# A change to a kernel

A Trainium2 kernel in raw Bass for eight cores. Each change is traced through the code before it is run; then its result is given, and at the end why.

## The inputs

From the reference program:

~~~python
D_MODEL = 1024
BATCH = 8
SEQ = 2048
DEPTH = 2
DEC_BATCH = 128
DEC_SEQ = 1
N_EVEN = (DEPTH + 1) // 2
N_ODD = DEPTH // 2
GLA_HEADS = 4
GLA_DK = D_MODEL // 2 // GLA_HEADS
GLA_DV = D_MODEL // GLA_HEADS
GLA_QK_WIDTH = GLA_HEADS * GLA_DK
GLA_V_WIDTH = GLA_HEADS * GLA_DV
GATE_RANK = 16
GATE_TEMP = 16.0
GLA_CHUNK = 64
SCONV_WIDTH = D_MODEL
SCONV_K = 3
CCONV_WIDTH = D_MODEL
CCONV_K = 31
RMS_EPS = 1e-6
LN_EPS = 1e-5
EVEN_SPLITS = (GLA_QK_WIDTH, GLA_QK_WIDTH, GLA_V_WIDTH, GLA_V_WIDTH, GATE_RANK,
               SCONV_WIDTH, SCONV_WIDTH, SCONV_WIDTH, SCONV_WIDTH)
EVEN_PROJ = sum(EVEN_SPLITS)
EVEN_MIX_WIDTH = GLA_V_WIDTH + SCONV_WIDTH
def setup_inputs(seed: int = 0) -> dict:
    key = jax.random.key(seed)
    ks = jax.random.split(key, 24)
    def nrm(k, shape, s):
        return jax.random.normal(k, shape, jnp.float32) * s
    return {
        'x_prompt': nrm(ks[0], (BATCH, SEQ, D_MODEL), 1.0),
        'x_sample': nrm(ks[1], (DEC_BATCH, DEC_SEQ, D_MODEL), 1.0),
        'state_gla': nrm(ks[2], (N_EVEN, DEC_BATCH, GLA_HEADS, GLA_DK, GLA_DV), 1.0),
        'state_sconv': nrm(ks[3], (N_EVEN, DEC_BATCH, SCONV_K - 1, SCONV_WIDTH), 1.0),
        'state_cconv': nrm(ks[4], (N_ODD, DEC_BATCH, CCONV_K - 1, CCONV_WIDTH), 0.5),
        'norm_g': 1.0 + nrm(ks[5], (DEPTH, D_MODEL), 0.02),
        'w_in_a': nrm(ks[6], (N_EVEN, D_MODEL, EVEN_PROJ), D_MODEL ** -0.5),
        'w_gate_up': nrm(ks[7], (N_EVEN, GATE_RANK, GLA_QK_WIDTH), GATE_RANK ** -0.5),
        'b_gate_up': nrm(ks[8], (N_EVEN, GLA_QK_WIDTH), 0.1),
        'gla_norm_g': 1.0 + nrm(ks[9], (N_EVEN, GLA_DV), 0.02),
        'w_sconv': nrm(ks[10], (N_EVEN, SCONV_K, SCONV_WIDTH), SCONV_K ** -0.5),
        'w_out_a': nrm(ks[11], (N_EVEN, EVEN_MIX_WIDTH, D_MODEL), EVEN_MIX_WIDTH ** -0.5),
        'w_in_c': nrm(ks[12], (N_ODD, D_MODEL, 3 * CCONV_WIDTH), D_MODEL ** -0.5),
        'b_in_c': nrm(ks[13], (N_ODD, 3 * CCONV_WIDTH), 0.02),
        'w_dwconv': nrm(ks[14], (N_ODD, CCONV_K, CCONV_WIDTH), CCONV_K ** -0.5),
        'b_dwconv': nrm(ks[15], (N_ODD, CCONV_WIDTH), 0.02),
        'ln_g': 1.0 + nrm(ks[16], (N_ODD, CCONV_WIDTH), 0.02),
        'ln_b': nrm(ks[17], (N_ODD, CCONV_WIDTH), 0.02),
        'w_out_c': nrm(ks[18], (N_ODD, CCONV_WIDTH, D_MODEL), CCONV_WIDTH ** -0.5),
        'b_out_c': nrm(ks[19], (N_ODD, D_MODEL), 0.02),
        'final_norm_g': 1.0 + nrm(ks[20], (D_MODEL,), 0.02),
    }
~~~

## The kernel

This version passes the check below. Parts that the changes do not touch are left out, as marked.

~~~python
import numpy as np
import ml_dtypes
from contextlib import ExitStack
import concourse.bass as bass
import concourse.mybir as mybir
from concourse.bass_utils import run_bass_kernel_spmd
F32 = mybir.dt.float32
BF16 = mybir.dt.bfloat16
AF = mybir.ActivationFunctionType
ALU = mybir.AluOpType
RMS_EPS = 1e-6
LN_EPS = 1e-5
NCORES = 8
NS = 16
TOK = 2048
# ... lines 16 to 35 left out
SMALLS = [("g0T", [128, 8]), ("g1T", [128, 8]), ("glaT", [128, 8]), ("wsT", [128, 8, 3]), ("wdT", [128, 8, 31]),
          ("bdw", [128, 8]), ("bdwg", [128, 32]), ("lng", [128, 8]), ("lnb", [128, 8]), ("binc", [128, 24])]
XTILES = [[0, 1, 2, 3], [4, 5, 6], [7, 8, 9], [10, 11, 12], [13, 14, 15, 16]]
class PsumUses:
    def __init__(self):
        self.count = [0] * 8
        self.of = {}
    def take(self, key, b):
        self.count[b] += 1
        self.of[key] = (b, self.count[b])
def build_nc():
    nc = bass.Bass("TRN2", target_bir_lowering=False)
    pe, dve, act, pool, sp = nc.tensor, nc.vector, nc.scalar, nc.gpsimd, nc.sync
    es = ExitStack()
    D = {}
    for name, shape, dt in IN_SPECS:
        D[name] = nc.dram_tensor(name, shape, dt, kind="ExternalInput").ap()
    for name, shape, dt in OUT_SPECS:
        D[name] = nc.dram_tensor(name, shape, dt, kind="ExternalOutput").ap()
    x1d = nc.dram_tensor("x1d", [TOK + NS, 1024], F32, kind="Internal").ap()
    ud = nc.dram_tensor("ud", [8, 128, 4, 512], BF16, kind="Internal").ap()
    yd = nc.dram_tensor("yd", [128, 8, 4, 512], F32, kind="Internal").ap()
    sems = {}
    def S(name):
        if name not in sems:
            sems[name] = es.enter_context(nc.semaphore(name))
        return sems[name]
    def sb(name, shape, dt, stack=None):
        return (stack or es).enter_context(nc.sbuf_tensor("sb_" + name, list(shape), dt))
# ... lines 65 to 76 left out
    Wab = [rr[:, c * 1024:(c + 1) * 1024].bitcast(BF16).rearrange("p (k g n) -> p k g n", k=8, g=2) for c in range(8)]
    Wz = rr[:, 8 * 1024:12 * 1024].bitcast(BF16).rearrange("p (c k n) -> p c k n", c=8, k=8)
    Woc = rr[:, 12 * 1024:16 * 1024].bitcast(BF16).rearrange("p (k n) -> p k n", k=8)
    fgbc = rr[:, 16 * 1024:17 * 1024]
    xo = [rr[:, i * 1024:(i + 1) * 1024] for i in range(8)]
# ... lines 82 to 90 left out
    sm = {nm: sb("c_" + nm, shp, F32) for nm, shp in SMALLS}
# ... lines 92 to 94 left out
    ssq2 = sb("ssq2", [128, 20], F32)
# ... lines 96 to 103 left out
    hT = sb("hT", [128, 8, TOK + NS], BF16)
# ... lines 105 to 160 left out
    qkp = xn1[:NS, :].bitcast(F32)
# ... lines 162 to 164 left out
    boutb = sb("boutb", [1, 1024], BF16, esC)
    row = sb("row", [128, 4, 128], F32, esC)
# ... lines 167 to 169 left out
    ysw = sb("ysw", [128, 8, 16], F32, esC)
    yss2 = sb("yss2", [128, 8, 2, 16], BF16, esC)
    ycTs = sb("ycTs", [128, 8, 16], BF16, esC)
    szs = sb("szs", [128, 8, 16], F32, esC)
# ... lines 174 to 177 left out
    scct = sb("scct", [128, 8, 16, 30], F32, esC1)
    ystage = [sb("ystage%d" % i, [128, 4, 512], F32, esC1) for i in range(2)]
# ... lines 180 to 182 left out
    X = [sb("X%d" % i, [128, 4, 520], BF16, esC1) for i in range(2)]
    uc = [sb("uc%d" % i, [128, 4, 512], BF16, esC1) for i in range(2)]
    sg = [sb("sg%d" % i, [128, 416], F32, esC1) for i in range(2)]
    esC1.close()
    esC2 = ExitStack()
    szc = [sb("szc%d" % i, [128, 512], F32, esC2) for i in range(8)]
    ycT = [sb("ycT%d" % i, [128, 8, 512], BF16, esC2) for i in range(2)]
# ... lines 190 to 200 stand in the diff
    n8 = [0]
    def r8(key):
        U.take(key, n8[0] % 8)
        n8[0] += 1
    def p1_steps():
        for b in range(5):
# ... lines 207 to 224 left out
    def r5(key):
        U.take(key, n5[0] % 5)
# ... lines 227 to 230 left out
    for t in range(16):
# ... lines 232 to 242 left out
        if t == 0:
            U.take("ob", 7)
# ... lines 245 to 251 left out
        U.take(("o0", t), 5)
        U.take(("o1", t), 6)
# ... lines 254 to 261 left out
        r5(("g0", t))
# ... lines 263 to 265 left out
        if t == 9:
            r5(("g0", 16))
            r5(("g1", 16))
# ... lines 269 to 274 left out
        r5(("g1", t))
# ... lines 276 to 281 left out
    for st in range(9):
        for b in range(5):
            if st == 0 and b == 0:
                U.take(("h1", 14), 4)
            if st == 0 and b == 2:
                U.take(("h1", 15), 5)
            if st < 8:
                U.take(("ca", st, b), 2 * ((5 * st + b) % 2))
                U.take(("cg", st, b), 2 * ((5 * st + b) % 2) + 1)
            if st > 0 and b < 4:
                U.take(("cy", 4 * st - 4 + b), 4 + b % 2)
    U.take("st0", 6)
    U.take("st1", 7)
    nz = [0]
# ... lines 296 to 324 stand in the diff
    full = [S("bank%d_full" % b) for b in range(8)]
    read = [S("bank%d_read" % b) for b in range(8)]
    def bk(key):
        return banks[U.of[key][0]]
    def bkb(key):
        return banks[U.of[key][0]][:].bitcast(BF16)
    def is_full(key):
        b, n = U.of[key]
        return full[b], n
    def is_read(key):
        b, n = U.of[key]
        return read[b], n
    def is_free(key):
        b, n = U.of[key]
        return read[b], n - 1
    def fills(key):
        return full[U.of[key][0]], 1
    def reads_out(key):
        return read[U.of[key][0]], 1
    def col0(t):
        return TOK if t == 16 else t * 128
    def nt(t):
        return NS if t == 16 else 128
# ... lines 348 to 351 left out
        sp.dma_start(out=xr[t % 3][:nt(t), :], in_=src).then_inc(S("x0_in%d" % (t % 3)), 16)
    def sp_x(t):
        if t >= 2:
            sp.wait_ge(S("x1_row%d" % (t % 2)), 32 * (t // 2))
            sp.wait_ge(S("dve_xn1"), t - 1)
        sp.dma_start(out=xt[t % 2][:], in_=D["x"][t * 128:(t + 1) * 128, :]).then_inc(S("x1_row%d" % (t % 2)), 16)
    def sp_A():
        for t in range(3):
            sp_x0(t)
        sp.dma_start(out=identb[:], in_=D["c_identb"]).then_inc(S("identb_in"), 16)
        for nm, _ in SMALLS:
            sp.dma_start(out=sm[nm][:], in_=D[nm]).then_inc(S("smalls_in"), 16)
        for t in range(3, 17):
            sp_x0(t)
        sp.dma_start(out=identf[:], in_=D["c_identf"]).then_inc(S("consts_in"), 16)
        sp.dma_start(out=trif[:], in_=D["c_trif"]).then_inc(S("consts_in"), 16)
        sp.dma_start(out=eye32[:], in_=D["c_eye32"]).then_inc(S("consts_in"), 16)
        sp.dma_start(out=phase[:], in_=D["c_phase"]).then_inc(S("consts_in"), 16)
        sp.dma_start(out=ssct[:], in_=D["ssct"]).then_inc(S("ssct_in"), 16)
        sp.dma_start(out=D["scs"][:, 0, :], in_=D["ssc"][:, 1, :]).then_inc(S("out_scs"), 16)
# ... lines 372 to 376 left out
        sp.dma_start(out=D["scs"][:, 1, :], in_=usT).then_inc(S("out_scs"), 16)
        sp.wait_ge(*is_read(("up", 0)))
        sp.dma_start(out=D["scp"].rearrange("j (c p) -> (j c) p", p=128), in_=ustT[:]).then_inc(S("out_scs"), 16)
        for t in range(16):
            for n in range(2):
                sp.wait_ge(*is_read(("out%d" % n, t)))
            sp.dma_start(out=x1d[t * 128:(t + 1) * 128, :], in_=xt[t % 2][:]).then_inc(S("x1_row%d" % (t % 2)), 16)
            if t < 14:
                sp_x(t + 2)
        sp.wait_ge(S("act_Sfin"), 4)
        sp.dma_start(out=D["glap"].rearrange("h d v -> d h v"), in_=Sfin).then_inc(S("out_glap"), 16)
    def rows(base, b, p):
        return base[512 * b:512 * (b + 1), :].rearrange("(i p) d -> p i d", p=4)[p]
    def sp_C():
# ... lines 391 to 456 stand in the diff
            sp.wait_ge(S("dve_dd"), 4 * (L - 3) + 4)
        sp.dma_start(out=ybl[L % 3][:].rearrange("k c (p n) -> k (c p) n", p=4),
                     in_=yd[:, 4 * h:4 * h + 4, :, 128 * b:128 * (b + 1)].rearrange("k c p n -> k (c p) n")).then_inc(S("yb_in%d" % (L % 3)), 16)
    def pool_wsc(c):
        if c >= 3:
            for nm in ("hb", "gc", "zb", "gb"):
# ... lines 463 to 468 left out
    def pool_A():
# ... lines 470 to 489 left out
            pool.dma_start(out=D["glas"][j // 2, 2 * (j % 2):2 * (j % 2) + 2].rearrange("h d v -> d h v"), in_=s0b[j % 4]).then_inc(S("s0_dma%d" % (j % 4)), 16)
            if j < 28:
                pool_s0(j + 4)
        pool.wait_ge(S("dve_oms"), 2)
        pool.dma_start(out=x1s, in_=D["xs"]).then_inc(S("xs_row"), 16)
# ... lines 495 to 529 stand in the diff
                pool.wait_ge(*is_read(("cz", b, c)))
                pool.tensor_tensor(out=ycT[b % 2][:, c, :], in0=sl[k % 2][:], in1=szc[c][:], op=ALU.mult).then_inc(S("pool_ycT"), 1)
        for i in range(4):
            pool.wait_ge(S("s0_dma%d" % i), 32 * 8)
    def pe_xT(t):
        n = nt(t)
        pe.wait_ge(S("dve_xn"), t + 1)
        pe.wait_ge(*is_free(("xT", t)))
        tv = bkb(("xT", t))
        for kc in range(8):
            mm = pe.transpose(tv[:, kc * n:(kc + 1) * n], xn0[t % 3][:n, kc * 128:(kc + 1) * 128], identb[:n, :n])
        mm.then_inc(*fills(("xT", t)))
    def pe_piece(c, b):
# ... lines 543 to 548 left out
        for nm, g in (("hb", 0), ("gc", 2), ("zb", 3), ("gb", 1)):
            key = ("P" + nm, c, b)
            pe.wait_ge(*is_free(key))
            for kc in range(8):
                mm = pe.matmul(bk(key)[:, :n], Wsc[c % 3][:, kc, g, :], hT[:, kc, 416 * b:416 * b + n], start=(kc == 0), stop=(kc == 7))
            mm.then_inc(*fills(key))
# ... lines 555 to 561 left out
    def pe_low(t):
# ... lines 563 to 566 left out
        pe.wait_ge(*is_free(("a", t)))
        for kc in range(8):
            mm = pe.matmul(bk(("a", t))[:16, :nt(t)], Wga[:, kc, :], hT[:, kc, col0(t):col0(t) + nt(t)], start=(kc == 0), stop=(kc == 7))
        mm.then_inc(*fills(("a", t)))
    def pe_la(t):
        pe.wait_ge(*is_read(("a", t)))
        pe.wait_ge(*is_free(("la", t)))
        pe.matmul(bk(("la", t))[:nt(t), :], aaug[0:17, :nt(t)], wgu[0:17, :], start=True, stop=True).then_inc(*fills(("la", t)))
    def pe_b(t):
        pe.wait_ge(*is_read(("la", t)))
        pe.wait_ge(*is_free(("b", t)))
        pe.matmul(bk(("b", t))[:], trib16[:], la[:], start=True, stop=True).then_inc(*fills(("b", t)))
        pe.wait_ge(*is_free(("bl", t)))
        for h in range(4):
            mm = pe.matmul(bk(("bl", t))[:, h:h + 1], la[:, h * 128:(h + 1) * 128], neg16[:, 0:1], start=True, stop=True)
        mm.then_inc(*fills(("bl", t)))
    def pe_proj(t, nm):
        if t in (0, 16):
            pe.wait_ge(S("w_in_" + nm[0]), 16)
        pe.wait_ge(*is_free((nm, t)))
        for kc in range(8):
            mm = pe.matmul(bk((nm, t))[:nt(t), :], hT[:, kc, col0(t):col0(t) + nt(t)], WG[nm][:, kc, :], start=(kc == 0), stop=(kc == 7))
        mm.then_inc(*fills((nm, t)))
# ... lines 590 to 639 left out
        for kc in range(8):
# ... lines 641 to 657 left out
        for kc in range(8):
# ... lines 659 to 669 left out
        for kc in range(8):
# ... lines 671 to 718 left out
        for half in range(2):
# ... lines 720 to 791 left out
    def pe_conv(g):
# ... lines 793 to 798 left out
        pe.wait_ge(*is_free(key))
        for m in range(9):
            mm = pe.matmul(bk(key)[:], Wcv[g % 8][:, m, :], X[c % 2][:, g % 4, 8 - m:520 - m], start=(m == 0), stop=(m == 8))
        mm.then_inc(*fills(key))
    def pe_stat(g):
        if g == 0:
            pe.wait_ge(*is_free("st0"))
            pe.wait_ge(*is_free("st1"))
        pe.wait_ge(S("dve_yst"), g + 1)
        pe.wait_ge(*is_read(("cy", g)))
        for i in range(2):
            mm = pe.matmul(bk("st%d" % i)[:], phase[:], yst[g % 2][:, i, :], start=(g == 0), stop=(g == 31))
            if g == 31:
                mm.then_inc(*fills("st%d" % i))
        if g < 31:
            mm.then_inc(S("pe_stat"), 1)
    def pe_z(b, c):
        key = ("cz", b, c)
        if b == 0 and c == 0:
            pe.wait_ge(S("wz_in"), 16 * 8)
        pe.wait_ge(*is_free(key))
        for kc in range(8):
            mm = pe.matmul(bk(key)[:], Wz[:, c, kc, :], hT[:, kc, 512 * b:512 * (b + 1)], start=(kc == 0), stop=(kc == 7))
        mm.then_inc(*fills(key))
    def pe_bc(b):
        if b == 0:
            pe.wait_ge(S("row_in"), 16)
            pe.wait_ge(S("act_rsl"), 1)
            pe.wait_ge(*is_free(("brs", 0)))
            pe.wait_ge(*is_free(("bnm", 0)))
        else:
            pe.wait_ge(S("dve_t2"), 8 * b)
        for key, src in ((("brs", b), rsl), (("bnm", b), nmr)):
            for p in range(4):
                mm = pe.matmul(bk(key)[:, 128 * p:128 * (p + 1)], row[:, p, :], src[:, 128 * b:128 * (b + 1)], start=True, stop=True)
            mm.then_inc(*fills(key))
    def pe_cout(key, lhs, n, ntok):
        pe.wait_ge(*is_free(key))
        pe.matmul(bk(key)[:ntok, :], onesb[0:1, :ntok], boutb[0:1, n * 512:(n + 1) * 512], start=True, stop=False)
        for c in range(8):
            mm = pe.matmul(bk(key)[:ntok, :], lhs[:, c, :], Woc[:, c, n * 512:(n + 1) * 512], start=False, stop=(c == 7))
        mm.then_inc(*fills(key))
    def pe_C():
        for c in range(9):
# ... lines 843 to 847 left out
            if c == 8:
                for i in range(4):
                    pe_z(0, i)
# ... lines 851 to 854 left out
                    pe_stat(g - 1)
        pe.wait_ge(S("dve_yss2"), 2)
        pe.wait_ge(*is_free("sts"))
        for c in range(8):
            mm = pe.matmul(bk("sts")[:, 0:32], onesdiv[:], yss2[:, c].rearrange("p a s -> p (a s)"), start=(c == 0), stop=(c == 7))
# ... lines 860 to 877 stand in the diff
                    pe.wait_ge(S("dve_ufs"), 8)
                    pe.wait_ge(S("dve_ufl"), 8)
                    pe.wait_ge(*is_free(("cT", i)))
# ... lines 881 to 898 stand in the diff
        if t >= 3:
            act.wait_ge(*is_full(("xT", t - 3)))
        act.activation(out=xn0[t % 3][:n, :], in_=xr[t % 3][:n, :], func=AF.Square, accum_out=ssq0[:n, t:t + 1]).then_inc(S("act_xsq"), 1)
        act.wait_ge(S("act_xsq"), t + 1)
        act.activation(out=rstd0[:n, t:t + 1], in_=ssq0[:n, t:t + 1], func=AF.Ln, scale=1.0 / 1024, bias=eps_r[:n, 0:1]).then_inc(S("act_xln"), 1)
        act.wait_ge(S("act_xln"), t + 1)
        act.activation(out=rstd0[:n, t:t + 1], in_=rstd0[:n, t:t + 1], func=AF.Exp, scale=-0.5).then_inc(S("act_xrs"), 1)
    def act_piece(c, b):
# ... lines 907 to 911 left out
        act.copy(out=hbs[k % 2][:, :n], in_=bk(("Phb", c, b))[:, :n]).then_inc(*reads_out(("Phb", c, b)))
        act.wait_ge(*is_full(("Pzb", c, b)))
        act.activation(out=szb[k % 2][:, :n], in_=bk(("Pzb", c, b))[:, :n], func=AF.Silu).then_inc(*reads_out(("Pzb", c, b)))
        act.wait_ge(*is_read(("Pgc", c, b)))
        act.activation(out=tb[k % 2][:, :n], in_=ub[k % 2][:, 2:2 + n], func=AF.Copy, scale=sm["wsT"][:, c, 2:3]).then_inc(S("act_t"), 1)
# ... lines 917 to 940 left out
    def act_v(t, n):
        key = ("v%d" % n, t)
        dst = vS if t == 16 else vbf[t % 2]
        act.wait_ge(*is_full(key))
        act.copy(out=dst[:nt(t), n * 512:(n + 1) * 512], in_=bk(key)[:nt(t), :]).then_inc(*reads_out(key))
# ... lines 946 to 972 left out
    def act_g(t, n):
# ... lines 974 to 978 left out
        dst = sgs[:, n * 512:(n + 1) * 512] if t == 16 else sgh[n][:]
# ... lines 980 to 984 left out
        act.copy(out=snr[:, j % 2, :], in_=s0r[:, j % 4, :]).then_inc(S("act_s0f"), 1)
    def act_x1(t):
        n = nt(t)
        src, jk = (x1s, oms) if t == 16 else (xt[t % 2], xn1)
        no = t if t < 12 else 12 if t == 16 else t + 1
        for half in range(2):
# ... lines 991 to 1000 left out
    def act_P2():
# ... lines 1002 to 1004 left out
        act.activation(out=aS, in_=bk(("la", 16))[:NS, :], func=AF.Exp, scale=-1.0 / 16).then_inc(*reads_out(("la", 16)))
# ... lines 1006 to 1010 left out
        act.copy(out=aT[:].rearrange("p h s -> p (h s)"), in_=bk(("pt", 16))[:, 0:64]).then_inc(*reads_out(("pt", 16)))
        act.wait_ge(*is_full(("pt2", 16)))
        act.copy(out=qT[:].rearrange("p h s -> p (h s)"), in_=bkb(("pt2", 16))[:, 0:64]).then_inc(*reads_out(("pt2", 16)))
# ... lines 1014 to 1017 left out
        for half in range(2):
            act.wait_ge(*is_full(("us", half)))
            act.copy(out=usT[:, half * 512:(half + 1) * 512], in_=bk(("us", half))[:16, :]).then_inc(*reads_out(("us", half)))
        act.wait_ge(*is_full(("up", 0)))
        act.copy(out=ustT[:], in_=bk(("up", 0))[:16, 0:128]).then_inc(*reads_out(("up", 0)))
# ... lines 1023 to 1053 left out
    def act_z(b, c):
        key = ("cz", b, c)
        act.wait_ge(*is_full(key))
        if b == 0 and c == 7:
            act.wait_ge(S("y_out0"), 64 * 4)
        if b > 0:
            act.wait_ge(S("pool_ycT"), 8 * b - 8 + c + 1)
        act.activation(out=szc[c][:].rearrange("k (p n) -> k p n", p=4), in_=bk(key)[:].rearrange("k (n p) -> k p n", p=4), func=AF.Silu,
                       bias=sm["binc"][:, 16 + c:17 + c]).then_inc(*reads_out(key))
    def act_sl(b, c):
        k = 8 * b + c
        act.wait_ge(S("dve_t2"), k + 1)
# ... lines 1066 to 1078 stand in the diff
        act.activation(out=rstd2[:n, q0:q1], in_=rstd2[:n, q0:q1], func=AF.Exp, scale=-0.5).then_inc(S("act_r2"), 1)
    def act_C():
        for c in range(9):
            for b in range(5):
                if c < 8:
                    k = 5 * c + b
                    n = 400 if b == 4 else 416
                    act.wait_ge(*is_full(("cg", c, b)))
                    if k >= 2:
                        act.wait_ge(*is_read(("ca", (k - 2) // 5, (k - 2) % 5)))
                    act.activation(out=sg[k % 2][:, :n], in_=bk(("cg", c, b))[:, :n], func=AF.Sigmoid, bias=sm["binc"][:, 8 + c:9 + c]).then_inc(*reads_out(("cg", c, b)))
            if c == 8:
                for i in range(4):
                    act_z(0, i)
            if c > 0:
                for b in range(4):
                    g = 4 * c - 4 + b
                    act.wait_ge(*is_full(("cy", g)))
                    if b == 0 and c >= 3:
                        act.wait_ge(S("y_out%d" % ((c - 1) % 2)), 64 * ((c - 1) // 2))
                    act.activation(out=ystage[(c - 1) % 2][:, b, :], in_=bk(("cy", g))[:], func=AF.Identity, bias=sm["bdwg"][:, g:g + 1]).then_inc(S("act_yc"), 1)
                    if g >= 2:
                        act.wait_ge(S("pe_stat"), g - 1)
                    act.activation(out=yst[g % 2][:, 1, :], in_=bk(("cy", g))[:], func=AF.Square, bias=sm["bdwg"][:, g:g + 1]).then_inc(*reads_out(("cy", g)))
        act.wait_ge(*is_full("sts"))
        act.activation(out=rsl[:, 512:528], in_=bk("sts")[:, 0:16], func=AF.Square).then_inc(S("act_msq"), 1)
        act.wait_ge(*is_full("st0"))
        act.activation(out=rsl[:, 0:512], in_=bk("st0")[:], func=AF.Square).then_inc(S("act_msq"), 1)
        act.wait_ge(S("dve_var"), 1)
        act.wait_ge(*is_read("st1"))
        act.activation(out=var[:], in_=var[:], func=AF.Ln, bias=eps_l[:, 0:1]).then_inc(S("act_vln"), 1)
        act.wait_ge(S("act_vln"), 1)
# ... lines 1111 to 1141 stand in the diff
        dve.tensor_scalar(out=xn0[t % 3][:n, :], in0=xr[t % 3][:n, :], scalar1=rstd0[:n, t:t + 1], scalar2=None, op0=ALU.mult).then_inc(S("dve_xn"), 1)
    def dve_hT(t):
        n = nt(t)
        dve.wait_ge(*is_full(("xT", t)))
        dve.tensor_tensor(out=hT[:, :, col0(t):col0(t) + n], in0=bkb(("xT", t))[:, 0:8 * n].rearrange("p (k t) -> p k t", k=8),
                          in1=sm["g0T"][:].rearrange("p (k o) -> p k o", o=1).broadcast_to([128, 8, n]), op=ALU.mult).then_inc(*reads_out(("xT", t)))
    def dve_piece(c, b):
# ... lines 1149 to 1156 left out
        dve.tensor_tensor(out=u[:, 2:2 + n], in0=bk(("Pgc", c, b))[:, :n], in1=hbs[k % 2][:, :n], op=ALU.mult).then_inc(*reads_out(("Pgc", c, b)))
# ... lines 1158 to 1168 left out
        dve.scalar_tensor_tensor(out=t[:, :m], in0=u[:, 1:1 + m], scalar=sm["wsT"][:, c, 1:2], in1=t[:, :m], op0=ALU.mult, op1=ALU.add).then_inc(S("dve_tap"), 1)
        dve.wait_ge(S("dve_tap"), 2 * k + 1)
        dve.scalar_tensor_tensor(out=t[:, :m], in0=u[:, 0:m], scalar=sm["wsT"][:, c, 0:1], in1=t[:, :m], op0=ALU.mult, op1=ALU.add).then_inc(S("dve_tap"), 1)
        if b == 4:
            for j in range(2):
                dve.wait_ge(S("dve_taps"), 2 * c + j)
                dve.scalar_tensor_tensor(out=t[:, 384:400], in0=ssct[:, c, j, :], scalar=sm["wsT"][:, c, j:j + 1], in1=t[:, 384:400], op0=ALU.mult, op1=ALU.add).then_inc(S("dve_taps"), 1)
        dve.wait_ge(*is_full(("Pgb", c, b)))
        dve.wait_ge(*is_read(("Pzb", c, b)))
        dve.tensor_tensor(out=z[:, :n], in0=bk(("Pgb", c, b))[:, :n], in1=z[:, :n], op=ALU.mult).then_inc(*reads_out(("Pgb", c, b)))
# ... lines 1179 to 1182 left out
        dve.tensor_tensor(out=yT[:, c, 416 * b:416 * b + n], in0=t[:, :n], in1=z[:, :n], op=ALU.mult).then_inc(S("dve_y"), 1)
# ... lines 1184 to 1243 left out
    def dve_om(t, n, no):
# ... lines 1245 to 1247 left out
        for hh in range(2):
            h = n * 2 + hh
            if t == 16:
                src, sc, gate, dst = osb[:, h * 256:(h + 1) * 256], rss, sgs[:, h * 256:(h + 1) * 256], oms
            else:
                src, sc, gate, dst = bk(("o%d" % n, t))[:, hh * 256:(hh + 1) * 256], rso, sgh[n][:, hh * 256:(hh + 1) * 256], om
            ins = dve.scalar_tensor_tensor(out=dst[:ntok, h * 256:(h + 1) * 256], in0=src, scalar=sc[:ntok, h:h + 1], in1=gate, op0=ALU.mult, op1=ALU.mult)
        ins.then_inc(*((S("dve_oms"), 1) if t == 16 else reads_out(("o%d" % n, t))))
    def dve_omT(t):
        n = nt(t)
        dst = omTs if t == 16 else omTf
        dve.wait_ge(*is_full(("omT", t)))
        dve.tensor_copy(out=dst[:, 0:8 * n], in_=bkb(("omT", t))[:, 0:8 * n]).then_inc(*reads_out(("omT", t)))
    def dve_out(t, n):
# ... lines 1262 to 1265 left out
        dst = (x1s if t == 16 else xt[t % 2])[:ntok, n * 512:(n + 1) * 512]
# ... lines 1267 to 1293 left out
    def dve_P2():
# ... lines 1295 to 1318 left out
        for t in range(16):
# ... lines 1320 to 1365 left out
            no = t if t < 10 else t + 1
# ... lines 1367 to 1379 left out
    def dve_u(c, b):
        k = 5 * c + b
        np_ = 384 if b == 4 else 416
# ... lines 1383 to 1398 left out
    def over_s(v):
        return v.rearrange("p (c o) -> p c o", o=1).broadcast_to([128, 8, 16])
# ... lines 1401 to 1409 left out
    def dve_sum_s():
# ... lines 1411 to 1418 left out
        dve.tensor_copy(out=yss2[:, :, 0, :], in_=yss[:]).then_inc(S("dve_yss2"), 1)
        dve.tensor_tensor(out=yss2[:, :, 1, :], in0=yss[:], in1=yss[:], op=ALU.mult).then_inc(S("dve_yss2"), 1)
    def dve_ln(b, c):
        k = 8 * b + c
        L = 2 * b + c // 4
        if c == 0:
            dve.wait_ge(*is_full(("brs", b)))
            dve.wait_ge(*is_full(("bnm", b)))
        if c % 4 == 0:
            dve.wait_ge(S("yb_in%d" % (L % 3)), 16 * (L // 3 + 1))
        dve.tensor_tensor(out=dd[k % 2][:], in0=ybl[L % 3][:, c % 4, :], in1=bk(("brs", b))[:], op=ALU.mult).then_inc(S("dve_dd"), 1)
        dve.wait_ge(S("dve_dd"), k + 1)
        if k >= 2:
            dve.wait_ge(S("act_sl"), k - 1)
        dve.tensor_tensor(out=t2[k % 2][:], in0=dd[k % 2][:], in1=bk(("bnm", b))[:], op=ALU.add).then_inc(S("dve_t2"), 1)
    def dve_ln_s():
        dve.tensor_tensor(out=ysw[:], in0=yss[:], in1=over_c(rsl[:, 512:528]), op=ALU.mult).then_inc(S("dve_ysw"), 1)
        dve.wait_ge(S("dve_ysw"), 2)
        dve.tensor_tensor(out=ysw[:], in0=ysw[:], in1=over_c(nmr[:, 512:528]), op=ALU.add).then_inc(S("dve_ysw"), 1)
        dve.wait_ge(S("dve_ysw"), 3)
        dve.tensor_tensor(out=ysw[:], in0=ysw[:], in1=over_s(sm["lng"][:]), op=ALU.mult).then_inc(S("dve_ysw"), 1)
        dve.wait_ge(S("dve_ysw"), 4)
        dve.tensor_tensor(out=ysw[:], in0=ysw[:], in1=over_s(sm["lnb"][:]), op=ALU.add).then_inc(S("dve_ysw"), 1)
    def dve_add(b, p, n):
        q = 4 * b + p
        key = ("cout", b, p, n)
        dve.wait_ge(*is_full(key))
        if n == 0:
            dve.wait_ge(S("xo_row%d" % (q % 8)), 32 * (q // 8) + 16)
        half = xo[q % 8][:, n * 512:(n + 1) * 512]
        dve.tensor_tensor(out=half, in0=bk(key)[:], in1=half, op=ALU.add).then_inc(*reads_out(key))
    def dve_fin(q, group):
        dve.wait_ge(S("act_r2"), group)
        t = xo[q % 8]
        dve.scalar_tensor_tensor(out=t, in0=t, scalar=rstd2[:, q:q + 1], in1=fgbc, op0=ALU.mult, op1=ALU.mult).then_inc(S("dve_fin"), 1)
    def dve_C():
        dve.wait_ge(*is_full(("out1", 15)))
        dve.wait_ge(S("xs_row"), 32)
        for i in range(2):
            dve.memset(X[i][:, :, 0:8], 0.0).then_inc(S("dve_pad"), 1)
# ... lines 1459 to 1474 left out
        dve.wait_ge(*is_full("sts"))
        dve.wait_ge(S("act_msq"), 1)
        dve.tensor_tensor(out=var[:, 512:528], in0=bk("sts")[:, 16:32], in1=rsl[:, 512:528], op=ALU.subtract).then_inc(S("dve_var"), 1)
        dve.wait_ge(*is_full("st1"))
        dve.wait_ge(S("act_msq"), 2)
        dve.tensor_tensor(out=var[:, 0:512], in0=bk("st1")[:], in1=rsl[:, 0:512], op=ALU.subtract).then_inc(*reads_out("st1"))
# ... lines 1481 to 1515 stand in the diff
    pool_C()
    pe_P1()
    pe_P2()
    pe_C()
    act_P1()
    act_P2()
# ... lines 1522 to 1527 left out
def _consts():
# ... lines 1529 to 1533 left out
    row = np.zeros((128, 4, 128), dtype=np.float32)
    for p in range(4):
        row[32 * p, p, :] = 1.0
    return {"c_row": row, "c_eye32": eye32, "c_phase": phase, "c_identb": identb, "c_identf": identf, "c_trif": trif}
# ... lines 1538 to 1551 left out
def make_in_maps(inp):
    f = lambda k: np.asarray(inp[k], dtype=np.float32)
    wa, wc = f("w_in_a")[0], f("w_in_c")[0]
    shared = {
# ... lines 1556 to 1558 left out
        "w_ab": _blocks(wc[:, 0:2048], 2), "w_z": _blocks(wc[:, 2048:3072], 1).reshape(8, 128, 8, 128), "w_oc": _km(f("w_out_c")[0]),
# ... lines 1560 to 1608 left out
~~~

## The check

Each version is built for the chip and then run in the instruction-level simulator with its race detector on. The run must end, and the outputs must be finite and agree with the reference within bounds. A version can fail by a data race, a semaphore race, a deadlock, NaN or inf, wrong values, a read of memory that it has not written, or a refusal by the build. The simulator fills memory that was never written with NaN and refuses most reads of bytes that still belong to an earlier tile.

## Change 1, to the kernel above

~~~diff
--- before.py
+++ after.py
@@ -190,11 +190,15 @@
     dd = [sb("dd%d" % i, [128, 512], F32, esC2) for i in range(2)]
     t2 = [sb("t2%d" % i, [128, 512], F32, esC2) for i in range(2)]
     sl = [sb("sl%d" % i, [128, 512], F32, esC2) for i in range(2)]
-    ybl = [sb("ybl%d" % i, [128, 4, 512], F32, esC2) for i in range(3)]
+    ybl2 = sb("ybl2", [128, 4, 512], F32, esC2)
     junk = sb("junk", [128, 1024], BF16, esC2)
+    sb("gap0", [128, 896], F32, esC2)
+    ybl1 = sb("ybl1", [128, 4, 512], F32, esC2)
+    sb("gap1", [128, 32], F32, esC2)
+    ybl = [sb("ybl0", [128, 4, 512], F32, esC2), ybl1, ybl2]
     xos = sb("xos", [16, 1024], F32, esC2)
-    usTc = ycT[1][:16, 0:4, :].rearrange("p c n -> p (c n)").bitcast(F32)
-    ccpb = ycT[1][:30, 4:8, :].rearrange("p c n -> p (c n)").bitcast(F32)
+    usTc = sb("usTc", [16, 1024], F32, esC2)
+    ccpb = sb("ccpb", [30, 1024], F32, esC2)
     esC2.close()
     esC.close()
     U = PsumUses()
@@ -296,29 +300,25 @@
     def rz(key):
         U.take(key, nz[0] % 3)
         nz[0] += 1
-    for c in range(4):
+    for c in range(8):
         rz(("cz", 0, c))
-    rz("sts")
     no = [0]
     def ro(key):
         U.take(key, 3 + no[0] % 3)
         no[0] += 1
-    for b in range(5):
-        if b < 4:
-            for c in range(4 if b == 0 else 0, 8):
-                rz(("cz", b, c))
-        if b == 0:
-            rz("czs")
-        if b < 4:
-            U.take(("brs", b), 6)
-            U.take(("bnm", b), 7)
-        if b == 1:
-            for i in range(4):
-                ro(("cT", i))
-        if b > 0:
-            for p in range(4):
-                for n in range(2):
-                    ro(("cout", b - 1, p, n))
+    ro("sts")
+    ro("czs")
+    for b in range(1, 4):
+        for c in range(8):
+            rz(("cz", b, c))
+    for i in range(4):
+        ro(("cT", i))
+    for b in range(4):
+        U.take(("brs", b), 6)
+        U.take(("bnm", b), 7)
+        for p in range(4):
+            for n in range(2):
+                ro(("cout", b, p, n))
         if b == 1:
             ro(("couts", 0))
             ro(("couts", 1))
@@ -391,66 +391,68 @@
         for n in range(2):
             sp.wait_ge(*is_read(("out%d" % n, 15)))
         sp.dma_start(out=wtap[:], in_=D["wtap"]).then_inc(S("wtap_in"), 16)
-        sp.dma_start(out=row[:], in_=D["c_row"]).then_inc(S("row_in"), 16)
-        sp.dma_start(out=scct[:], in_=D["scct"]).then_inc(S("scct_in"), 16)
-        sp.wait_ge(S("out_glap"), 16)
-        sp.dma_start(out=fgbc, in_=D["fgbc"]).then_inc(S("fg_in"), 16)
-        sp.dma_start(out=D["ccs"][:, 0:29, :], in_=D["scc"][:, 1:30, :]).then_inc(S("out_ccs"), 16)
-        for c in range(9):
-            if c < 8:
-                sp.wait_ge(*is_read(("ca", c, 4)))
-                sp.dma_start(out=ud[c], in_=uc[c % 2][:]).then_inc(S("u_out%d" % (c % 2)), 16)
-                sp.wait_ge(S("u_out%d" % (c % 2)), 16 * (c // 2 + 1))
-                if c >= 2:
-                    sp.wait_ge(*is_full(("cy", 4 * c - 5)))
-                for r in range(4):
-                    sp.dma_start(out=X[c % 2][32 * r:32 * r + 32, :, 8:520], in_=ud[c].rearrange("(g q) r n -> q r g n", g=4)[:, r]).then_inc(S("x_cv%d" % (c % 2)), 16)
+        for c in range(8):
+            sp.wait_ge(*is_read(("ca", c, 4)))
+            sp.dma_start(out=ud[c], in_=uc[c % 2][:]).then_inc(S("u_out%d" % (c % 2)), 16)
+            sp.wait_ge(S("u_out%d" % (c % 2)), 16 * (c // 2 + 1))
+            if c >= 2:
+                sp.wait_ge(*is_full(("cy", 4 * c - 5)))
+            for r in range(4):
+                sp.dma_start(out=X[c % 2][32 * r:32 * r + 32, :, 8:520], in_=ud[c].rearrange("(g q) r n -> q r g n", g=4)[:, r]).then_inc(S("x_cv%d" % (c % 2)), 16)
             if c > 0:
-                sp.wait_ge(*is_read(("cy", 4 * c - 1)))
-                for p in range(4):
-                    sp.dma_start(out=yd.rearrange("(g q) c p n -> q g c p n", g=4)[:, :, c - 1, p, :],
-                                 in_=ystage[(c - 1) % 2][32 * p:32 * p + 32, :, :]).then_inc(S("y_out%d" % ((c - 1) % 2)), 16)
-        sp.wait_ge(*is_full(("cg", 7, 4)))
+                sp_yd(c - 1)
+            if c == 0:
+                sp.dma_start(out=row[:], in_=D["c_row"]).then_inc(S("row_in"), 16)
+                for i in range(2):
+                    sp.wait_ge(S("x1_row%d" % i), 256)
+                sp.wait_ge(S("xs_row"), 32)
+            if c == 1:
+                sp.dma_start(out=scct[:], in_=D["scct"]).then_inc(S("scct_in"), 16)
+            if c == 3:
+                sp.wait_ge(S("out_glap"), 16)
+                sp.dma_start(out=fgbc, in_=D["fgbc"]).then_inc(S("fg_in"), 16)
+            if c == 5:
+                sp.dma_start(out=D["ccs"][:, 0:29, :], in_=D["scc"][:, 1:30, :]).then_inc(S("out_ccs"), 16)
+            sp.wait_ge(*is_full(("cg", c, 4)))
+            sp.dma_start(out=xo[c], in_=rows(x1d, c // 4, c % 4)).then_inc(S("xo_row%d" % c), 16)
         for i in range(2):
-            sp.wait_ge(S("x1_row%d" % i), 256)
-        sp.wait_ge(S("xs_row"), 32)
-        for q in range(8):
-            sp.dma_start(out=xo[q], in_=rows(x1d, q // 4, q % 4)).then_inc(S("xo_row%d" % q), 16)
+            sp.wait_ge(S("u_out%d" % i), 64)
+            sp.wait_ge(S("y_out%d" % i), 64 * 2)
+        sp_y(0)
+        sp.dma_start(out=xos[:], in_=x1d[TOK:TOK + NS, :]).then_inc(S("xos_in"), 16)
+        sp_yd(7)
         for i in range(2):
             sp.wait_ge(S("y_out%d" % i), 64 * 4)
-        sp.wait_ge(S("dve_yss2"), 2)
-        sp_y(0)
-        sp.wait_ge(*is_read("st0"))
-        sp_y(1)
-        sp_y(2)
-        sp.dma_start(out=xos[:], in_=x1d[TOK:TOK + NS, :]).then_inc(S("xos_in"), 16)
-        sp_y(3)
-        sp_y(4)
+        for L in range(1, 5):
+            sp_y(L)
         for i in range(4):
             sp.wait_ge(*is_read(("cT", i)))
-        sp.dma_start(out=D["ccs"][:, 29, :], in_=usTc).then_inc(S("out_ccs"), 16)
-        sp.dma_start(out=D["ccp"], in_=ccpb).then_inc(S("out_ccs"), 16)
-        for L in range(5, 7):
+        sp.dma_start(out=D["ccs"][:, 29, :], in_=usTc[:]).then_inc(S("out_ccs"), 16)
+        sp.dma_start(out=D["ccp"], in_=ccpb[:]).then_inc(S("out_ccs"), 16)
+        for L in range(5, 8):
             sp_y(L)
         for b in range(4):
-            if b == 1:
-                sp_y(7)
             for p in range(4):
                 q = 4 * b + p
                 sp.wait_ge(S("dve_fin"), q + 1)
                 sp.dma_start(out=rows(D["y"], b, p), in_=xo[q % 8]).then_inc(S("xo_row%d" % (q % 8)), 16)
-            if b == 0:
-                sp.wait_ge(S("dve_fins"), 1)
-                sp.dma_start(out=D["ys"], in_=xos[:]).then_inc(S("out_ys"), 16)
             if b < 2:
                 for p in range(4):
                     q = 4 * b + p
                     sp.wait_ge(S("xo_row%d" % q), 32)
                     sp.dma_start(out=xo[q], in_=rows(x1d, b + 2, p)).then_inc(S("xo_row%d" % q), 16)
+            if b == 2:
+                sp.wait_ge(S("dve_fins"), 1)
+                sp.dma_start(out=D["ys"], in_=xos[:]).then_inc(S("out_ys"), 16)
         sp.wait_ge(S("out_ccs"), 48)
         sp.wait_ge(S("out_ys"), 16)
         for q in range(8):
             sp.wait_ge(S("xo_row%d" % q), 64)
+    def sp_yd(c):
+        sp.wait_ge(*is_read(("cy", 4 * c + 3)))
+        for p in range(4):
+            sp.dma_start(out=yd.rearrange("(g q) c p n -> q g c p n", g=4)[:, :, c, p, :],
+                         in_=ystage[c % 2][32 * p:32 * p + 32, :, :]).then_inc(S("y_out%d" % (c % 2)), 16)
     def sp_y(L):
         b, h = divmod(L, 2)
         if L >= 3:
@@ -495,35 +497,44 @@
         for n in range(2):
             pool.wait_ge(*is_read(("out%d" % n, 16)))
         pool.dma_start(out=x1d[TOK:TOK + NS, :], in_=x1s).then_inc(S("xs_row"), 16)
-        for c in range(8):
-            if c == 0:
-                pool.wait_ge(*is_full(("q", 15)))
-                pool.wait_ge(*is_full(("k", 15)))
-            if c == 4:
+        pool.wait_ge(*is_full(("q", 15)))
+        pool.wait_ge(*is_full(("k", 15)))
+        for c in range(4):
+            pool.dma_start(out=Wab[c], in_=D["w_ab"][c]).then_inc(S("wab_in%d" % c), 16)
+    def pool_w(c):
+        if c in (2, 3):
+            if c == 2:
                 pool.wait_ge(*is_full(("v0", 15)))
                 pool.wait_ge(*is_full(("v1", 15)))
-            pool.dma_start(out=Wab[c], in_=D["w_ab"][c]).then_inc(S("wab_in%d" % c), 16)
-        pool.wait_ge(*is_full(("g0", 15)))
-        pool.wait_ge(*is_full(("g1", 15)))
-        for c in range(8):
-            pool.dma_start(out=Wz[:, c], in_=D["w_z"][c]).then_inc(S("wz_in"), 16)
-        for n in range(2):
-            pool.wait_ge(*is_full(("out%d" % n, 15)))
-        pool.dma_start(out=boutb[:], in_=D["bout"]).then_inc(S("bout_in"), 16)
-        pool.dma_start(out=Woc, in_=D["w_oc"]).then_inc(S("woc_in"), 16)
+            for i in range(2 * c, 2 * c + 2):
+                pool.dma_start(out=Wab[i], in_=D["w_ab"][i]).then_inc(S("wab_in%d" % i), 16)
+        if c in (4, 5):
+            if c == 4:
+                pool.wait_ge(*is_full(("g0", 15)))
+                pool.wait_ge(*is_full(("g1", 15)))
+            for i in range(4 * c - 16, 4 * c - 12):
+                pool.dma_start(out=Wz[:, i], in_=D["w_z"][i]).then_inc(S("wz_in"), 16)
+        if c == 6:
+            for n in range(2):
+                pool.wait_ge(*is_full(("out%d" % n, 15)))
+            pool.dma_start(out=boutb[:], in_=D["bout"]).then_inc(S("bout_in"), 16)
+            pool.dma_start(out=Woc, in_=D["w_oc"]).then_inc(S("woc_in"), 16)
     def pool_C():
         pool.wait_ge(S("wtap_in"), 16)
         for g in range(32):
             if g >= 8:
                 pool.wait_ge(*is_full(("cy", g - 8)))
+                if g % 4 == 0:
+                    pool_w(g // 4)
             pool.tensor_tensor(out=Wcv[g % 8][:].rearrange("k m (p c) -> k (m p) c", p=4),
                                in0=eye32[:].rearrange("k (o c) -> k o c", o=1).broadcast_to([128, 36, 32]),
                                in1=wtap[:, g, :].rearrange("k (j o) -> k j o", o=1).broadcast_to([128, 36, 32]), op=ALU.mult).then_inc(S("pool_wcv"), 1)
         for b in range(4):
             for c in range(8):
                 k = 8 * b + c
-                if c == 0 and b == 1:
-                    pool.wait_ge(S("out_ccs"), 48)
+                if c == 0 and b == 0:
+                    for i in range(2):
+                        pool.wait_ge(S("y_out%d" % i), 64 * 4)
                 if c == 0 and b >= 2:
                     pool.wait_ge(*is_full(("cout", b - 2, 3, 1)))
                 pool.wait_ge(S("act_sl"), k + 1)
@@ -860,18 +871,18 @@
         mm.then_inc(*fills("sts"))
         pe_z(0, 4)
         pe_stat(31)
-        for b in range(5):
-            if b < 4:
-                for c in range(5 if b == 0 else 0, 8):
-                    pe_z(b, c)
-            if b == 0:
-                pe.wait_ge(*is_free("czs"))
-                for c in range(8):
-                    for kc in range(8):
-                        mm = pe.matmul(bk("czs")[:, 16 * c:16 * c + 16], Wz[:, c, kc, :], hT[:, kc, TOK:TOK + NS], start=(kc == 0), stop=(kc == 7))
-                mm.then_inc(*fills("czs"))
-            if b < 4:
-                pe_bc(b)
+        pe_z(0, 5)
+        pe_z(0, 6)
+        pe.wait_ge(*is_free("czs"))
+        for c in range(8):
+            for kc in range(8):
+                mm = pe.matmul(bk("czs")[:, 16 * c:16 * c + 16], Wz[:, c, kc, :], hT[:, kc, TOK:TOK + NS], start=(kc == 0), stop=(kc == 7))
+        mm.then_inc(*fills("czs"))
+        pe_bc(0)
+        pe_z(0, 7)
+        for b in range(1, 4):
+            for c in range(8):
+                pe_z(b, c)
             if b == 1:
                 for i in range(4):
                     src, np_ = (ufs, 16) if i < 2 else (ufl, 30)
@@ -881,18 +892,22 @@
                     for cc in range(4):
                         mm = pe.transpose(bk(("cT", i))[:np_, cc * 128:(cc + 1) * 128], src[:, (i % 2) * 4 + cc, :], identf[:])
                     mm.then_inc(*fills(("cT", i)))
-            if b > 0:
-                pe.wait_ge(S("pool_ycT"), 8 * b)
-                if b == 1:
-                    pe.wait_ge(S("woc_in"), 16)
-                    pe.wait_ge(S("bout_in"), 16)
-                for p in range(4):
-                    for n in range(2):
-                        pe_cout(("cout", b - 1, p, n), ycT[(b - 1) % 2][:, :, 128 * p:128 * (p + 1)], n, 128)
-            if b == 1:
+                pe_bc(1)
+                pe.wait_ge(S("woc_in"), 16)
+                pe.wait_ge(S("bout_in"), 16)
+            pe_outs(b - 1)
+            if b < 3:
+                pe_bc(b + 1)
+            if b == 2:
                 pe.wait_ge(S("dve_ycTs"), 1)
                 for n in range(2):
                     pe_cout(("couts", n), ycTs, n, NS)
+        pe_outs(3)
+    def pe_outs(b):
+        pe.wait_ge(S("pool_ycT"), 8 * b + 8)
+        for p in range(4):
+            for n in range(2):
+                pe_cout(("cout", b, p, n), ycT[b % 2][:, :, 128 * p:128 * (p + 1)], n, 128)
     def act_x(t):
         n = nt(t)
         act.wait_ge(S("x0_in%d" % (t % 3)), 16 * (t // 3 + 1))
@@ -1066,13 +1081,14 @@
         if k >= 2:
             act.wait_ge(S("pool_ycT"), k - 1)
         act.activation(out=sl[k % 2][:], in_=t2[k % 2][:], func=AF.Silu, scale=sm["lng"][:, c:c + 1], bias=sm["lnb"][:, c:c + 1]).then_inc(S("act_sl"), 1)
-    def act_fin(no, q0, q1):
-        for q in range(q0, q1):
-            n = NS if q == 16 else 128
-            for half in range(2):
-                act.wait_ge(*is_read(("couts", half) if q == 16 else ("cout", q // 4, q % 4, half)))
-            act.wait_ge(S("act_ssq2"), fin_no(q))
-            act.activation(out=junk[:n, :], in_=xos[:] if q == 16 else xo[q % 8], func=AF.Square, accum_out=ssq2[:n, q:q + 1]).then_inc(S("act_ssq2"), 1)
+    def act_sq(q):
+        n = NS if q == 16 else 128
+        for half in range(2):
+            act.wait_ge(*is_read(("couts", half) if q == 16 else ("cout", q // 4, q % 4, half)))
+        act.wait_ge(S("act_ssq2"), fin_no(q))
+        act.activation(out=junk[:n, :], in_=xos[:] if q == 16 else xo[q % 8], func=AF.Square, accum_out=ssq2[:n, q:q + 1]).then_inc(S("act_ssq2"), 1)
+    def act_rs(no, q0, q1):
+        n = NS if q0 == 16 else 128
         act.wait_ge(S("act_ssq2"), fin_no(q1 - 1) + 1)
         act.activation(out=rstd2[:n, q0:q1], in_=ssq2[:n, q0:q1], func=AF.Ln, scale=1.0 / 1024, bias=eps_r[:n, 0:1]).then_inc(S("act_r2ln"), 1)
         act.wait_ge(S("act_r2ln"), no + 1)
@@ -1111,31 +1127,44 @@
         act.activation(out=rsl[:], in_=var[:], func=AF.Exp, scale=-0.5).then_inc(S("act_rsl"), 1)
         for c in range(4, 8):
             act_z(0, c)
-        for b in range(4):
-            for c in range(8):
-                act_sl(b, c)
-            if b == 0:
-                act.wait_ge(*is_read("czs"))
-                act.activation(out=szs[:], in_=szs[:], func=AF.Silu).then_inc(S("act_szs"), 1)
-                act.wait_ge(S("dve_ysw"), 5)
-                act.activation(out=ysw[:], in_=ysw[:], func=AF.Silu).then_inc(S("act_ysw"), 1)
-            if b < 3:
-                for c in range(8):
-                    act_z(b + 1, c)
-            if b == 0:
-                for i in range(4):
-                    act.wait_ge(*is_full(("cT", i)))
-                    np_, dst = (16, usTc) if i < 2 else (30, ccpb)
-                    act.copy(out=dst[:, (i % 2) * 512:(i % 2 + 1) * 512], in_=bk(("cT", i))[:np_, :]).then_inc(*reads_out(("cT", i)))
-            if b == 1:
-                act_fin(0, 0, 4)
-                act_fin(1, 16, 17)
-            elif b > 1:
-                act_fin(b, 4 * b - 4, 4 * b)
-        act_fin(4, 12, 14)
-        act_fin(5, 14, 16)
+        for c in range(8):
+            act_sl(0, c)
+            if c > 0:
+                act_z(1, c - 1)
+        act_z(1, 7)
+        for i in range(4):
+            act.wait_ge(*is_full(("cT", i)))
+            np_, dst = (16, usTc) if i < 2 else (30, ccpb)
+            act.copy(out=dst[:np_, (i % 2) * 512:(i % 2 + 1) * 512], in_=bk(("cT", i))[:np_, :]).then_inc(*reads_out(("cT", i)))
+        for c in range(8):
+            act_sl(1, c)
+            if c in (3, 5, 7):
+                act_sq((c - 3) // 2)
+        act_sq(3)
+        act_rs(0, 0, 4)
+        for c in range(8):
+            act_z(2, c)
+            act_sl(2, c)
+        act.wait_ge(*is_read("czs"))
+        act.activation(out=szs[:], in_=szs[:], func=AF.Silu).then_inc(S("act_szs"), 1)
+        act.wait_ge(S("dve_ysw"), 5)
+        act.activation(out=ysw[:], in_=ysw[:], func=AF.Silu).then_inc(S("act_ysw"), 1)
+        for q in range(4, 8):
+            act_sq(q)
+        act_rs(1, 4, 8)
+        for c in range(8):
+            act_z(3, c)
+            act_sl(3, c)
+        for q in range(8, 12):
+            act_sq(q)
+        act_sq(16)
+        act_rs(2, 8, 12)
+        act_rs(3, 16, 17)
+        for q in range(12, 16):
+            act_sq(q)
+            act_rs(q - 8, q, q + 1)
     def fin_no(q):
-        return 4 if q == 16 else q if q < 4 else q + 1
+        return 12 if q == 16 else q if q < 12 else q + 1
     def dve_x(t):
         n = nt(t)
         dve.wait_ge(S("act_xrs"), t + 1)
@@ -1481,35 +1510,51 @@
         dve.wait_ge(S("act_rsl"), 1)
         dve.scalar_tensor_tensor(out=nmr[:, 512:528], in0=bk("sts")[:, 0:16], scalar=-1.0, in1=rsl[:, 512:528], op0=ALU.mult, op1=ALU.mult).then_inc(*reads_out("sts"))
         dve.scalar_tensor_tensor(out=nmr[:, 0:512], in0=bk("st0")[:], scalar=-1.0, in1=rsl[:, 0:512], op0=ALU.mult, op1=ALU.mult).then_inc(*reads_out("st0"))
-        for b in range(5):
-            for c in range(8):
-                if b < 4:
-                    dve_ln(b, c)
-                if b == 0 and c == 3:
-                    dve.wait_ge(*is_full("czs"))
-                    dve.tensor_tensor(out=szs[:], in0=bk("czs")[:, 0:128].rearrange("p (c s) -> p c s", c=8),
-                                      in1=over_s(sm["binc"][:, 16:24]), op=ALU.add).then_inc(*reads_out("czs"))
-                if b > 0:
-                    dve_add(b - 1, c // 2, c % 2)
-                if b > 1 and c > 3:
-                    dve_fin(4 * b - 12 + c, (1, 3, 4)[b - 2])
-            if b == 0:
-                dve_ln_s()
-                dve.wait_ge(S("act_szs"), 1)
-                dve.wait_ge(S("act_ysw"), 1)
-                dve.tensor_tensor(out=ycTs[:], in0=ysw[:], in1=szs[:], op=ALU.mult).then_inc(S("dve_ycTs"), 1)
-            if b == 1:
-                dve.wait_ge(S("xos_in"), 16)
-                for n in range(2):
-                    dve.wait_ge(*is_full(("couts", n)))
-                    half = xos[:, n * 512:(n + 1) * 512]
-                    dve.tensor_tensor(out=half, in0=bk(("couts", n))[:NS, :], in1=half, op=ALU.add).then_inc(*reads_out(("couts", n)))
-                dve.wait_ge(S("fg_in"), 16)
-            if b == 2:
-                dve.wait_ge(S("act_r2"), 2)
+        for c in range(8):
+            dve_ln(0, c)
+        dve.wait_ge(*is_full("czs"))
+        dve.tensor_tensor(out=szs[:], in0=bk("czs")[:, 0:128].rearrange("p (c s) -> p c s", c=8),
+                          in1=over_s(sm["binc"][:, 16:24]), op=ALU.add).then_inc(*reads_out("czs"))
+        for c in range(10):
+            if c < 8:
+                dve_ln(1, c)
+            if c >= 2:
+                dve_add(0, (c - 2) // 2, c % 2)
+        dve.wait_ge(S("fg_in"), 16)
+        for c in range(8):
+            dve_ln(2, c)
+        dve_ln_s()
+        dve.wait_ge(S("act_szs"), 1)
+        dve.wait_ge(S("act_ysw"), 1)
+        dve.tensor_tensor(out=ycTs[:], in0=ysw[:], in1=szs[:], op=ALU.mult).then_inc(S("dve_ycTs"), 1)
+        for q in range(4):
+            dve_add(1, q, 0)
+            dve_add(1, q, 1)
+            dve_fin(q, 1)
+        dve.wait_ge(S("xos_in"), 16)
+        for n in range(2):
+            dve.wait_ge(*is_full(("couts", n)))
+            half = xos[:, n * 512:(n + 1) * 512]
+            dve.tensor_tensor(out=half, in0=bk(("couts", n))[:NS, :], in1=half, op=ALU.add).then_inc(*reads_out(("couts", n)))
+        for c in range(8):
+            dve_ln(3, c)
+        for q in range(4):
+            dve_add(2, q, 0)
+            dve_add(2, q, 1)
+            dve_fin(4 + q, 2)
+        for q in range(4):
+            dve_add(3, q, 0)
+            dve_add(3, q, 1)
+            if q == 0:
+                dve.wait_ge(S("act_r2"), 4)
                 dve.scalar_tensor_tensor(out=xos[:], in0=xos[:], scalar=rstd2[:NS, 16:17], in1=fgbc[:NS, :], op0=ALU.mult, op1=ALU.mult).then_inc(S("dve_fins"), 1)
-        for q in range(12, 16):
-            dve_fin(q, 5 if q < 14 else 6)
+            if q < 2:
+                dve_fin(8 + 2 * q, 3)
+                dve_fin(9 + 2 * q, 3)
+            else:
+                dve_fin(10 + q, 3 + q)
+        dve_fin(14, 7)
+        dve_fin(15, 8)
     sp_A()
     sp_C()
     pool_A()
~~~

### Trace

1. The diff, in order.
 - Allocations: `ybl` becomes three separately placed tensors with `gap0` and `gap1`; `usTc` and `ccpb` leave `ycT[1]`.
 - PSUM plan: `cz(0,0..7)` come first on banks 0-2; `sts`, `czs`, `cT`, `cout`, `couts` rotate over 3-5; `brs`/`bnm` stay on 6/7.
 - `sp_C`: the `row`, `scct`, `fgbc`, `ccs` and `xo` loads move into the c loop; new `sp_yd`; `sp_y(0)` and `xos` load before `sp_yd(7)`.
 - Pool: `Wab[4..7]`, `Wz`, `Woc` move into `pool_w`; the b=0 multiply waits for `y_out`, and the `out_ccs` wait at b=1 goes.
 - PE, ACT and DVE: the tail is reordered; `act_fin` splits into `act_sq` and `act_rs`; `fin_no` gives q=16 number 12.

2. Layout of the closed-and-reused stack, in bytes from `scct`. Old stack: `scct` 0-15360, `ystage0` to 23552, `ystage1` to 31744; lines 180-182 are left out; then X, `uc`, `sg`. New stack: `szc` 0-16384, `ycT` to 32768, `dd`/`t2`/`sl` to 45056, `ybl2` 45056-53248, `junk` to 55296, `gap0` to 58880, `ybl1` 58880-67072, `gap1` to 67200, `ybl0` 67200-75392, `xos` to 79488, `usTc` to 83584, `ccpb` to 87680. If the hidden lines hold `wtap` (4608), eight `Wcv` (18432) and two `yst` (4096), they end at 58880. Then X is 58880-67200, `uc` 67200-75392 and `sg` 75392-78720. The gaps fit that exactly: `ybl1` lies on X, `ybl0` on `uc`, `xos` on `sg`. This is inference, though a strong fit. Growth is about 9 KB past the old end of 78720; the whole total cannot be formed from the printed lines.

3. Is `ybl0` loaded while `uc` is still being sent? `sp.wait_ge(S("u_out%d" % i), 64)` needs all four sends from each buffer. SP has also passed `is_read(("ca", 7, 4))`. Closed for `uc`. `xos` over `sg` rests on the same ca read, whose DVE lines (1383-1398) are left out.

4. Does `sp_y(0)` read `yd` too early, or can its wait of 128 be met by later blocks? It reads c 0..3; each block adds 4×16=64, so blocks 0,2 make 128 on `y_out0` and 1,3 make 128 on `y_out1`. Block 4 is issued only after `is_read(("cy", 19))`, and ACT writes ystage for block 4 only after `y_out0` ≥ 64*(4//2)=128. So block 4 cannot supply the first 128. Block 5 is alike on `y_out1`. Every wait sits at the end of a group, and a later group on the same semaphore is issued only once that count is reached; together these answer the DMA page's shared-semaphore warning in the Trainium skill.

5. `ybl1` and `ybl2` load after `sp_yd(7)` and `y_out` ≥ 256. That passes `is_read(("cy", 31))`, hence the last conv matmul, so X and `Wcv` are finished. Could `ybl2` hit `yst`, still read by `pe_stat(31)`? The old `ybl[0]` occupied the same 45056-53248 and loaded without waiting for `st0`, while the old `sp_y(1)` just above did wait for it. That places `yst` outside 45056-53248. `junk` may touch it, but ACT first writes `junk` in `act_sq(0)`, long after `st0` is read. The removed `dve_yss2` wait guards nothing visible in these buffers; `dve_sum_s` is left out.

6. The `xo` loads. `xo[c]` and `Wab[c]` are the same bytes. SP waits `is_full(("cg", c, 4))`; the order of `ca` before `cg` is in left-out lines, though the old single wait on `cg(7,4)` used the same ending. The `x1d` rows are complete: `x1_row` 256 is eight tiles × 32, and `xs_row` 32 is a load and a store.

7. `pool_w`. g=8 gives c=2 (Wab 4,5), g=12 gives Wab 6,7, g=16 and 20 give Wz, g=24 gives Woc. At g=8 Pool has waited for `cy` 0, made in PE's c=1; Wab 4 is first needed at c=4. `wz_in` reaches 128 after g=20. The old waits on q/k, v, g and out go with each load. No cycle.

8. `scct` now loads at SP c=1, after `read cy 3`. Would a DVE wait on `scct_in` before that stall? ACT's `cy` 2 needs `pe_stat` ≥ 1, hence `dve_yst` ≥ 1, so a DVE wait placed in c=0 or early c=1 would hang. The DVE lines (1401-1409, 1459-1474) are left out; this remains open.

9. PSUM against PE order. `cz(0,0..7)` take banks 0,1,2,0,1,2,0,1. Before `pe_bc(0)`, `cz(0,4..6)` need only `cz(0,1..3)` read, which ACT does at c==8. `cz(0,7)` needs `cz(0,4)`, read after `act_rsl`; PE issues it after `pe_bc(0)`, which needs only the st reads and `act_rsl`. `sts` is bank 3, `czs` 4, `cT` 5,3,4,5, then `cout`. `cT2` needs `czs` read, which DVE does after `dve_ln(0,7)`. `couts` follow `cout(1)` in both the plan and PE. No order mismatch.

10. Tail, block 1. ACT runs `sl(0,c)` then `z(1,c-1)`, which needs `pool_ycT` ≥ c, i.e. the product of `sl(0,c-1)`: met. The Pool first waits y_out 256, posted by SP independently of Pool's `ycT` products. In DVE's second loop c=2 adds cout(0,0,0), c=3 adds (0,0,1). ACT's `act_sq(0)` follows `sl(1,3)`, after DVE's `ln(1,3)`; `ln(1,5)` needs `act_sl` ≥ 12, given by `sl(1,3)` itself. So `sq(0)` waits only on adds DVE can reach. `sq(1)` and `sq(2)` pair with c=5 and 7 likewise.

11. Blocks 2 and 3. `pe_bc(2)` needs `dve_t2` 16, from ln(1,7). SP's `sp_y(4)` needs `dve_dd` 8, then the cT reads, then 12, 16, 20 for L=5..7; 20 comes from `ln(2,3)`, before any SP wait on `dve_fin`. ACT does `szs`/`ysw` after `sl(2,7)`; DVE's `dve_ln_s` follows `ln(2,7)`, so `act_szs` and `act_ysw` arrive. `couts` then waits `dve_ycTs`, after `pe_bc(3)`. DVE reads `couts` before `ln(3)`, and PE's `z(3)` follows. Pool at b=2,3 waits `cout(b-2,3,1)` full before reusing `ycT`.

12. Counts at the end. `fin_no`: 0..11, 12 for q=16, then 13..16. `act_rs` numbers 0..7 run in order, so `act_r2` goes 1..8. DVE asks group 1 for q 0-3, 2 for 4-7, 3 for 8-11, 4 for `xos`, and 5,6,7,8 for q 12..15. Add (2,0) needs `xo_row0` 48: load, store, reload, with the store after `dve_fin` 1. Add (3,0) needs `xo_row4` 48, after `fin(4)`. The final 64 and `out_ccs` 48 agree.

13. `usTc` and `ccpb` are written by ACT from `cT` on `dst[:np_, ...]`, 16 and 30 partitions, before SP reads them after the cT reads. With their own bytes the removed `out_ccs` wait is not needed.

14. Weighing: no visible count or order fails. The riskiest new access is the early `sp_y(0)` into `ybl0` over `uc`, closed by the `u_out` ≥ 64 wait. The residual risks are the unseen place where DVE waits for `scct_in`, then the unseen reads of `sg` and total space. The forecast is a pass.

Verdict before the run: it passes the check (chance of passing: 82 in 100).

### Result

The version passed the check. It also gave the right result on a Trainium2 chip.

## Why change 1 passed

A near version failed with a data race:

~~~text
RaceCondition: Single-core race (core 0)
WRITE(sb_rr) without proper synchronization with prior op READ(sb_rr) that updates xo_row2 to 64, but this WRITE only waited on xo_row2 >= 48. The prior op is SDMA packets on HWDGE queue of SP (qSPDynamicHW) engines 0,1,2,3,4,5,6,7,8,9,10,11,12,13,14,15 (#183 on engine 0).
Prior Instruction I-383 :  SP DMACopy out=[dt.float32@y_set+1050624:[[4096, 128], [1, 1024]]] in=[dt.float32@sb_rr_set+2048:[[17408, 128], [1, 1024]]] queue=qSPDynamicHW mode=Copy oob_is_err=True cce_op=AluOpType.bypass single_packet=False ant_dge_precooked=True  update:S[xo_row2]+=16
[cut]
~~~

From that version to this one:

~~~diff
--- before.py
+++ after.py
@@ -1549,7 +1549,10 @@
                 dve.wait_ge(S("act_r2"), 4)
                 dve.scalar_tensor_tensor(out=xos[:], in0=xos[:], scalar=rstd2[:NS, 16:17], in1=fgbc[:NS, :], op0=ALU.mult, op1=ALU.mult).then_inc(S("dve_fins"), 1)
-            dve_fin(8 + q, 3)
-            if q > 0:
-                dve_fin(11 + q, 4 + q)
+            if q < 2:
+                dve_fin(8 + 2 * q, 3)
+                dve_fin(9 + 2 * q, 3)
+            else:
+                dve_fin(10 + q, 3 + q)
+        dve_fin(14, 7)
         dve_fin(15, 8)
     sp_A()
~~~

The tail could most easily have broken at the output stores. SP sends row q after `sp.wait_ge(S("dve_fin"), q + 1)`. That counter counts finishes and does not say which row finished, so the wait is right only if DVE calls `dve_fin` in ascending q. The rule comes from the code.

This version finishes 0 to 7, then 8, 9 at q=0, 10, 11 at q=1, 12 at q=2, 13 at q=3, then 14 and 15. Count q+1 therefore always means that row q is scaled.

The near version called `dve_fin(8 + q, 3)` and, for q above 0, `dve_fin(11 + q, 4 + q)`: 8, 9, 12, 10, 13, 11, 14, 15. Row 12 brought the count to 11, which releases SP's store of row 10 before `dve_fin(10)`.

The message fits. I-383 reads `sb_rr` at 2048, which is `xo[2]`, and writes `y` at 1050624 = 1026 × 1024, row block 2, p=2, so q=10. It takes `xo_row2` to 64. DVE had waited only for 48, in `dve_add`. The printed part of the message does not name the writer, but once the count is 11 the only DVE write of `xo[2]` left in the code is `dve_fin(10)`. By the same count row 11 could also go out early (not run).

The trace in hindsight. The forecast was right. The "only" in step 9 leaves out the wait of `pe_bc(0)` on `row_in`, a load that SP sends at c=0. Steps 9 to 11 closed the reordered PSUM, ACT and DVE waits. Step 12 matched each `dve_fin` with its `act_r2` group, but never set the order of the calls against SP's `q + 1`, the place where the near version broke; step 14 named the early `sp_y(0)` as riskiest instead. Steps 2 and 5 rest on a guessed layout of left-out buffers, step 3 on unseen reads of `sg`, step 6 on the unseen order of `ca` before `cg`, and step 8 on the unseen wait for `scct_in`. The result settles the open doubts of step 14 for this build: the `scct_in` wait does not hang, no race on `sg` is reported, and the space suffices.

To carry over. When finishing calls that bump one shared counter are reordered, write out the call order and check that each consumer's count, here `q + 1`, still means that its own buffer is finished.
